# A change to a kernel

A Trainium2 kernel in raw Bass. Each change is traced through the code before it is run; then its result is given, and at the end why.

## The inputs

From the reference program:

~~~python
D_MODEL = 1024
BATCH = 1
SEQ = 256
DEPTH = 2
HEAD_DIM = 64
BRANCH_WIDTH = 256
N_HEADS_A = 4
IDX_HEADS = 4
IDX_DIM = 32
TOPK_MAX = 256
N_GROUPS_B = 4
GROUP_DIM_B = 64
CHUNK = 128
N_HEADS_C = 4
CONV_WIDTH = 3
Q_BLOCK = 128
ROPE_THETA = 10000.0
N_BRANCH = 4
N_EXPERT_GROUPS = 4
EXPERTS_PER_GROUP = 8
N_EXPERTS = N_EXPERT_GROUPS * EXPERTS_PER_GROUP
TOPK_IN_GROUP = 2
D_EXPERT = 256
MOE_BLOCK = 128
EPS = 1e-6
SPLIT_SIZES = (BRANCH_WIDTH, BRANCH_WIDTH, BRANCH_WIDTH,
               IDX_HEADS * IDX_DIM, IDX_DIM, IDX_HEADS,
               BRANCH_WIDTH, BRANCH_WIDTH,
               BRANCH_WIDTH, BRANCH_WIDTH, BRANCH_WIDTH,
               BRANCH_WIDTH, BRANCH_WIDTH, BRANCH_WIDTH,
               N_BRANCH * D_MODEL)
W_IN_COLS = sum(SPLIT_SIZES)
kernel_name = 'hybrid_gated_mixer_hmoe'
_drawn_inputs = setup_inputs
def setup_inputs(seed: int = 0) -> dict:
    key = jax.random.key(seed)
    ks = jax.random.split(key, 19)
    def nrm(k, shape, fan):
        return jax.random.normal(k, shape, jnp.float32) * fan ** -0.5
    def noise(k, shape, s):
        return jax.random.normal(k, shape, jnp.float32) * s
    return {
        'x': jax.random.normal(ks[0], (BATCH, SEQ, D_MODEL), jnp.float32),
        'positions': jnp.broadcast_to(jnp.arange(SEQ, dtype=jnp.int32), (BATCH, SEQ)),
        'norm1_g': 1.0 + noise(ks[1], (DEPTH, D_MODEL), 0.02),
        'w_in': nrm(ks[2], (DEPTH, D_MODEL, W_IN_COLS), D_MODEL),
        'sgu_ln_g': 1.0 + noise(ks[3], (DEPTH, BRANCH_WIDTH), 0.02),
        'sgu_ln_b': noise(ks[4], (DEPTH, BRANCH_WIDTH), 0.02),
        'w_spatial': nrm(ks[5], (DEPTH, N_GROUPS_B, CHUNK, CHUNK), CHUNK),
        'b_spatial': 1.0 + noise(ks[6], (DEPTH, N_GROUPS_B, CHUNK), 0.1),
        'conv_w': nrm(ks[7], (DEPTH, CONV_WIDTH, BRANCH_WIDTH), CONV_WIDTH),
        'w_branch': nrm(ks[8], (DEPTH, N_BRANCH, BRANCH_WIDTH, D_MODEL), BRANCH_WIDTH),
        'w_out': nrm(ks[9], (DEPTH, D_MODEL, D_MODEL), D_MODEL),
        'norm2_g': 1.0 + noise(ks[10], (DEPTH, D_MODEL), 0.02),
        'w_router_group': nrm(ks[11], (DEPTH, D_MODEL, N_EXPERT_GROUPS), D_MODEL),
        'b_router_group': noise(ks[12], (DEPTH, N_EXPERT_GROUPS), 0.01),
        'w_router_expert': nrm(ks[13], (DEPTH, D_MODEL, N_EXPERTS), D_MODEL),
        'b_router_expert': noise(ks[14], (DEPTH, N_EXPERTS), 0.01),
        'w_exp_gate': nrm(ks[15], (DEPTH, N_EXPERTS, D_MODEL, D_EXPERT), D_MODEL),
        'w_exp_up': nrm(ks[16], (DEPTH, N_EXPERTS, D_MODEL, D_EXPERT), D_MODEL),
        'w_exp_down': nrm(ks[17], (DEPTH, N_EXPERTS, D_EXPERT, D_MODEL), D_EXPERT),
        'norm_f_g': 1.0 + noise(ks[18], (D_MODEL,), 0.02),
    }
def setup_inputs(seed=0):
    import zlib
    import numpy as np
    out = dict(_drawn_inputs(seed))
    spreads = {}
    factors = {'sgu_ln_g': 3.628, 'sgu_ln_b': 3.573, 'b_router_group': 4.051, 'norm_f_g': 2.908}
    for name, (base, spread) in spreads.items():
        noise = np.random.default_rng([zlib.crc32(name.encode()), seed]).standard_normal(out[name].shape)
        drawn = base * np.exp(spread * noise) if base else spread * noise
        out[name] = __import__('jax').numpy.asarray(drawn.astype(out[name].dtype))
    for name, factor in factors.items():
        out[name] = (out[name] * factor).astype(out[name].dtype)
    return out
~~~

## The kernel

This version passes the check below. Parts that the changes do not touch are left out, as marked.

~~~python
import math
from contextlib import ExitStack
import numpy as np
import concourse.bass as bass
from concourse import mybir
F32 = mybir.dt.float32
F32R = mybir.dt.float32r
I32 = mybir.dt.int32
ACT = mybir.ActivationFunctionType
ALU = mybir.AluOpType
AX = mybir.AxisListType
D = 1024
T = 256
DEPTH = 2
P = 128
TT = T // P
C = D // P
BW = 256
# ... lines 19 to 22 left out
NE, NG, EG = 32, 4, 8
# ... lines 24 to 27 left out
MASKED = -1.0e30
# ... lines 29 to 37 left out
MIXER_UNITS = [("in", b[0], b[1], h)
# ... lines 39 to 47 left out
MRING = 9
UNIT = 2048
HALF = UNIT // 2
SPLITS = 4
GE = 4
GROUPS = NE // GE
# ... lines 54 to 60 stand in the diff
ACC = (7, 4, 3, 6)
# ... lines 62 to 71 stand in the diff
for _e in range(RD + 1, NE):
    if _e + 2 < NE:
        NEXT_LOADS.append(("gu", _e + 2))
    NEXT_LOADS.append(("d", _e))
def down_name(e, l):
    return DOWNS[l][(e - 1) % RD] if e else "first"
PG2, PBS, PCW, PBR = 0, C, C + 4, C + 10
NSMALL = PBR + NG + NE
PER_LAYER = dict(
# ... lines 81 to 83 left out
    conv_y=1, ln_var=1, ln_root=1, vn_dve=1, vn_done=1, sgu_mm=1, yb_done=1, yT_mm=2, yT_hi_out=4, yT_lo_out=4,
    la_mm=2, la_max=2, la_exp=2, gate_prod=8, gate_sum=6, mid_mm=2, wide_mm=4, x_mid=3,
    route_mm=2, gmax=1, gexp=1, emax=1, eexp=1, member_ok=1,
    rank_mm=1, passes_ok=1,
    pick_ok=GROUPS, wpick_ok=GROUPS, gath_mm=2 * GROUPS, gath_out=2 * GROUPS, scat_T=GROUPS, scatT_out=GROUPS,
    gu_mm=NE, silu_out=NE, hid_out=NE, hid_T=NE, hidT_out=NE, down_mm=NE, y_act=NE, y_dve=NE,
    scat_mm=4 * GROUPS - 4, x_add=4 * GROUPS, tile_mm=2)
def build(nc, x_in, positions, norm1_g, w_in, sgu_ln_g, sgu_ln_b, w_spatial, b_spatial, conv_w, w_branch,
          w_out, norm2_g, w_rg, b_rg, w_re, b_re, w_eg, w_eu, w_ed, norm_f_g, out):
    ctx = ExitStack()
    with ctx:
        def sb(name, shape, dt=F32):
            return ctx.enter_context(nc.sbuf_tensor(name, shape, dt))
        def over(name, shape, words):
            return nc.alloc_sbuf_tensor_at(name, shape, F32R, offset=arena + 4 * words)
        arena = (nc.sbuf_base + 31) // 32 * 32
# ... lines 100 to 107 stand in the diff
        hT_lo = over("hT_lo", [P, C, T], LATE + 5 * UNIT)
        yT_hi = over("yT_hi", [P, 2, 2, T], LATE + 6 * UNIT)
        yT_lo = over("yT_lo", [P, 2, 2, T], LATE + 6 * UNIT + HALF)
        hT = late[:, 4 * UNIT:5 * UNIT].rearrange("p (c t) -> p c t", c=C)
        x = sb("x", [P, TT, D])
        wide = sb("wide", [P, TT, D])
        qkr = sb("qkr", [P, TT, 512])
        first_down = sb("first_down", [P, UNIT])
        tmpP = first_down[:, 0:HALF].rearrange("p (t n) -> p t n", t=TT)
        idx = sb("idx", [P, TT, 256])
        br = sb("br", [P, 2, TT, 512])
# ... lines 119 to 134 stand in the diff
        slot_no = sb("slot_no", [P, SLOTS])
        slot_cur = sb("slot_cur", [P, SLOTS])
        slots_on = sb("slots_on", [P, SLOTS])
        desc = sb("desc", [P, EG])
        limits = sb("limits", [P, MAXPASS])
        eps_t = sb("eps_t", [P, 1])
        scal = sb("scal", [P, 64])
        g_rows = wide[0:2 * DEPTH * C, 1, 0:P]
        gT = sb("gT", [P, 2 * DEPTH * C])
        ir_bc = y_ab[:, 0, 0:T]
        npass = sb("npass", [1, 1], I32)
        bn = sb("bn", [P, TT, 6])
        wt = sb("wt", [P, TT, NE])
        rankm = sb("rankm", [P, TT, NE])
        def att(k):
            return ring[:, (MRING * 2 + k) * HALF:(MRING * 2 + k + 1) * HALF]
        qkT_a = att(0).rearrange("p (m t) -> p m t", m=4)
        zc = att(1).rearrange("p (h s) -> p h s", h=NH)
        sc = att(2).rearrange("p (h s) -> p h s", h=NH)
        pT = att(3).rearrange("p (b h q) -> p b h q", b=2, h=NH)
        uv = att(4).rearrange("p (t n) -> p t n", t=TT)
        vi = att(5)[:, 0:TT * 420].rearrange("p (t n) -> p t n", t=TT)
# ... lines 157 to 159 left out
        score_of = (mb[:, 0:P], mb[:, P:])
# ... lines 161 to 164 left out
        diag = mb[:, 0:T].rearrange("p (t s) -> p t s", t=TT)
        pick = idx[:, :, 0:P]
        wpick = idx[:, :, P:2 * P]
        hG = [b_.rearrange("p (c s) -> p c s", c=C) for b_ in
              (qkr[:, :, :].rearrange("p a n -> p (a n)"), yy[:, :, :, :].rearrange("p a t n -> p (a t n)"))]
        y_slots = [tmpP[:, :, :].rearrange("p a n -> p (a n)"), vl[:, :, :, :].rearrange("p a t n -> p (a t n)")]
        scat_r = qkr[:, :, :].rearrange("p a (i n) -> p (a i) n", i=2).rearrange("p i (t s) -> p i t s", t=TT)
        y_r = vl[:, :, :, :].rearrange("p a t n -> p (a t) n")
        brf = br[:, :, :, :].rearrange("p a b n -> p (a b n)")
        scatT = wr[:, :, :].rearrange("p c e -> p (c e)")[:, 0:2 * P].rearrange("p (t s) -> p t s", t=TT)
# ... lines 175 to 185 stand in the diff
            return ctx.enter_context(nc.semaphore(name))
# ... lines 187 to 193 stand in the diff
        layer_loaded, gain_loaded = sem("layer_loaded"), sem("gain_loaded")
        router_loaded, last_half = sem("router_loaded"), sem("last_half")
        out_stored, x_out = sem("out_stored"), sem("x_out")
        out_act, out_dve, gained = sem("out_act"), sem("out_dve"), sem("gained")
        tab, dve_c, pool_c = sem("tab"), sem("dve_c"), sem("pool_c")
        squares, root, inv_rms = sem("squares"), sem("root"), sem("inv_rms")
        hi_done, lo_done, half_used, xn_act = (
            sem("hi_done"), sem("lo_done"), sem("half_used"), sem("xn_act"))
        tr_out, diag_ok, ir_mm, gain_mm, gain_out = (
            sem("tr_out"), sem("diag_ok"), sem("ir_mm"), sem("gain_mm"), sem("gain_out"))
        xT_mm, xT_hi, xT_lo, ws_T = (
            sem("xT_mm"), sem("xT_hi"), sem("xT_lo"), sem("ws_T"))
        ws_ready, block_out, rot_i, rot_a, idx_T = (
            sem("ws_ready"), sem("block_out"), sem("rot_i"), sem("rot_a"), sem("idx_T"))
        idx_out, rel_mm, rel_out, qk_T, qk_out = (
            sem("idx_out"), sem("rel_mm"), sem("rel_out"), sem("qk_T"), sem("qk_out"))
        zc_mm, zc_out, zabs, zln, zarg = (
            sem("zc_mm"), sem("zc_out"), sem("zabs"), sem("zln"), sem("zarg"))
        zexp, pT_mm, pT_out, pv_mm, y_out = (
            sem("zexp"), sem("pT_mm"), sem("pT_out"), sem("pv_mm"), sem("y_out"))
        conv_y, ln_var, ln_root, vn_dve, vn_done = (
            sem("conv_y"), sem("ln_var"), sem("ln_root"), sem("vn_dve"), sem("vn_done"))
        sgu_mm, yb_done, yT_mm, yT_hi_out, yT_lo_out = (
            sem("sgu_mm"), sem("yb_done"), sem("yT_mm"), sem("yT_hi_out"), sem("yT_lo_out"))
        la_mm, la_max, la_exp, gate_prod, gate_sum = (
            sem("la_mm"), sem("la_max"), sem("la_exp"), sem("gate_prod"), sem("gate_sum"))
# ... lines 220 to 226 stand in the diff
        scat_T, scatT_out, gu_mm, silu_out = (
            sem("scat_T"), sem("scatT_out"), sem("gu_mm"), sem("silu_out"))
        hid_out, hid_T, hidT_out, down_mm = (
            sem("hid_out"), sem("hid_T"), sem("hidT_out"), sem("down_mm"))
        y_act, y_dve, scat_mm, x_add = sem("y_act"), sem("y_dve"), sem("scat_mm"), sem("x_add")
        tile_mm = [sem(f"tile_mm{q}") for q in range(4)]
        half_loaded = sem("half_loaded")
        x_slot, x_diff, x_pick, x_wpick, x_gath, x_hG = (
            sem("x_slot"), sem("x_diff"), sem("x_pick"), sem("x_wpick"), sem("x_gath"), sem("x_hG"))
        x_wT, x_scatT, x_load, x_gu, x_silu, x_hid = (
            sem("x_wT"), sem("x_scatT"), sem("x_load"), sem("x_gu"), sem("x_silu"), sem("x_hid"))
        x_end = sem("x_end")
        x_hT, x_hidT, x_dn, x_y, x_sc, x_sum = (
            sem("x_hT"), sem("x_hidT"), sem("x_dn"), sem("x_y"), sem("x_sc"), sem("x_sum"))
        def layer_count(layer):
            return lambda s_, v: (s_, PER_LAYER[s_.name] * layer + v)
        w_in_v = w_in.rearrange("l (c p) n -> l p c n", c=C)
        w_br_v = w_branch.rearrange("l b (k p) n -> l b p k n", p=P)
        w_out_v = w_out.rearrange("l (c p) n -> l p c n", p=P)
        w_eg_v = w_eg.rearrange("l e (p c) f -> (l e) p c f", c=C)
        w_eu_v = w_eu.rearrange("l e (p c) f -> (l e) p c f", c=C)
        w_ed_v = w_ed.rearrange("l e (p k) d -> (l e) p k d", k=2)
        def slot(s):
            return ring[:, s * UNIT:(s + 1) * UNIT]
# ... lines 251 to 261 left out
        def raw_half(v, l):
            s = stage(v // 2, l)
            return half_view(ring[:, s * UNIT + (v % 2) * HALF:s * UNIT + (v % 2 + 1) * HALF], v)
        def load_mixer_unit(sp, u, l):
            kind = MIXER_UNITS[u]
            s = stage(u, l)
            if kind[0] == "in":
                _, c0, n, h = kind
                dst = slot(s).rearrange("p (k n) -> p k n", k=4)[:, :, 0:n]
                src = w_in_v[l][:, 4 * h:4 * h + 4, c0:c0 + n]
            elif kind[0] == "branch":
                dst = slot(s).rearrange("p (k n) -> p k n", k=2)
                src = w_br_v[l][kind[1]]
            else:
                dst = slot(s).rearrange("p (k n) -> p k n", k=2)
                src = w_out_v[l][:, 2 * kind[1]:2 * kind[1] + 2, :]
            sp.dma_start(dst, src).then_inc(st_loaded[s], 16)
        AT = {"att": MRING * UNIT}
# ... lines 280 to 285 stand in the diff
            if name in LATE_AT:
                return late[:, LATE_AT[name]:LATE_AT[name] + 2 * UNIT]
            return ring[:, AT[name]:AT[name] + 2 * UNIT]
        def down_slot(e, l):
            name = down_name(e, l)
# ... lines 291 to 293 left out
                return brf
            if name in LATE_AT:
                return late[:, LATE_AT[name]:LATE_AT[name] + UNIT]
# ... lines 297 to 303 stand in the diff
            k = (e - 1) % RD
            return (d_loaded[k], 16 * (l * len(range(k + 1, NE, RD)) + (e - 1) // RD + 1))
        def gu_bank(e):
            return 2 if e >= NE - 2 else 2 + e % 2
# ... lines 308 to 311 left out
        def load_unit_halves(sp, u, l):
            _, c0, n, h = MIXER_UNITS[u]
            s = stage(u, l)
            for j, loaded in enumerate((half_loaded, st_loaded[s])):
                sp.dma_start(slot(s).rearrange("p (k n) -> p k n", k=4)[:, 2 * j:2 * j + 2, 0:n],
# ... lines 317 to 326 stand in the diff
            for k in range(2):
                sp.dma_start(down_slot(NE - 1, l)[:, D * k:D * k + D], w_ed_v[l * NE + NE - 1][:, k, :])\
                    .then_inc(halves[k], 16)
# ... lines 330 to 332 left out
        x_pair, x_down = ring[:, MRING * UNIT:(MRING + 2) * UNIT], ring[:, (MRING + 2) * UNIT:]
        inv_freq = (ROPE_THETA ** (-np.arange(0, HD, 2) / HD)).astype(np.float32)
        SMALL_LOADS = 3 + 3 * DEPTH
# ... lines 336 to 338 left out
        xg = ring[:, UNIT:2 * UNIT].rearrange("p (t d) -> p t d", t=TT)
# ... lines 340 to 366 left out
        def g1_col(l, c):
            return gT[:, C * l + c:C * l + c + 1]
        def g2_col(l, c):
            return gT[:, C * (DEPTH + l) + c:C * (DEPTH + l) + c + 1]
# ... lines 371 to 374 left out
        xp = [x[:, t, :].rearrange("p (q c) -> p c q", c=C) for t in range(TT)]
        xnp = [wide[:, t, :].rearrange("p (c q) -> p c q", c=C) for t in range(TT)]
        def bank(b, n=1):
            return ps[:, b, :] if n == 1 else ps[:, b:b + n, :]
        with nc.Block() as whole:
            @whole.tensor
            def _(pe):
                pe.wait_ge(pool_c, 2)
# ... lines 383 to 387 left out
                for l in range(DEPTH):
# ... lines 389 to 408 left out
                    def in_half(v, use, layout="natural", between=None):
# ... lines 410 to 414 left out
                        begin, end = chunks[0][0] == 0, chunks[-1][0] == C - 1
# ... lines 416 to 422 left out
                        elif layout == "transposed":
# ... lines 424 to 659 left out
                    def router_logits(t, q):
                        pe.wait_ge(*(L(xT_lo, 10), L(xT_lo, 11), L(xT_lo, 12), L(xT_lo, 13))[2 * t + q])
                        for c in range(4 * q, 4 * q + 4):
                            ins = mm(ps[:, t, 0:NG + NE], hT[:, c, P * t:P * t + P], wr[:, c, :],
                                     start=(c == 0), stop=(c == C - 1), skip_group_check=True)
# ... lines 665 to 690 left out
                    m0, m1 = member[:, 0:1, :], member[:, 1:2, :]
                    mm(ps[:, 2, 0:64], incl_T[:], member[:], start=True, stop=False, skip_group_check=True)
# ... lines 693 to 697 left out
                    def gather(g, dst_done):
                        for b in range(2):
# ... lines 700 to 702 left out
                                    ins = mm(ps[:, b, P * c:P * c + P], wide[:, t, P * cc:P * cc + P],
                                             pick[:, t, :], start=(t == 0), stop=(t == TT - 1),
                                             skip_group_check=True)
                            if dst_done is gath_mm or b == 1:
                                ins.then_inc(dst_done, 1)
                    def gate_up(w, hg, i, b, done, second_half=None):
                        w = w.rearrange("p (s c f) -> p s c f", s=2, c=C)
                        for c in range(C):
                            if c == C // 2 and second_half is not None:
                                pe.wait_ge(*second_half)
                            for j in range(4):
                                ins = mm(ps[32 * j:32 * j + 32, b, 0:P], hg[:, c, SLOTS * i:SLOTS * i + SLOTS],
                                         w[:, :, c, 64 * j:64 * j + 64], start=(c == 0), stop=(c == C - 1))
                        ins.then_inc(done, 1)
# ... lines 717 to 741 left out
                    def gate_up_expert(e):
                        pe.wait_ge(*gu_loads(e, l))
                        if e % GE == 0:
                            pe.wait_ge(*L(gath_out, 2 * (e // GE) + 1))
                        if e == NE - 2:
# ... lines 747 to 752 stand in the diff
                        if e == NE - 1:
                            pe.wait_ge(last_half, 16 * (l + 1))
                        else:
                            pe.wait_ge(*d_loads(e, l))
# ... lines 757 to 763 left out
                    def wpick_by_tiles():
                        pe.wait_ge(*L(wpick_ok, GROUPS))
                        pe.wait_ge(*L(hid_out, LASTG + 1))
                        for i in range(GE):
# ... lines 768 to 774 left out
                    def scatter_expert(e):
# ... lines 776 to 781 left out
                        for t in range(TT):
                            for q in range(4):
                                ins = mm(ps[:, ACC[q], 256 * t:256 * t + 256], scat_r[32 * q:32 * q + 32, i, t, :],
                                         y_r[32 * q:32 * q + 32, i, :], start=(i == 0 and t == 0), stop=(i == GE - 1),
                                         skip_group_check=True)
                                if i == GE - 1:
                                    ins.then_inc(tile_mm[q], 1)
                    def scatter_group(g, banks):
                        pe.wait_ge(*L(scatT_out, g + 1))
                        pe.wait_ge(*L(y_act, GE * g + GE))
                        pe.wait_ge(*L(y_dve, GE * g + GE))
# ... lines 793 to 811 left out
                    for e in range(NE):
                        g, i = e // GE, e % GE
# ... lines 814 to 831 left out
                        if e == NE // 2:
                            pe.wait_ge(*L(passes_ok, 1))
# ... lines 834 to 841 left out
                def extra_pass():
                    n = pe.snap(extra)
                    pe.wait_ge(x_pick, n + 1)
                    gather(0, x_gath)
                    pe.wait_ge(x_wpick, n + 1)
                    wpick_transposes(x_wT)
                    pe.wait_ge(x_hG, n + 1)
                    for i in range(GE):
                        pe.wait_ge(x_load, 192 * n + 48 * (i + 1))
                        gate_up(x_pair, hG[0], i, 2, x_gu)
                        pe.wait_ge(x_hid, 4 * n + i + 1)
                        for k in range(2):
                            ins = mm(ps[:, 4, SLOTS * k:SLOTS * k + SLOTS], hid[:, 0, k::2],
                                     ident[0:SLOTS, 0:SLOTS], start=True, stop=True)
                        ins.then_inc(x_hT, 1)
# ... lines 857 to 868 left out
                for l in range(DEPTH):
# ... lines 870 to 879 left out
            def _(sp):
# ... lines 881 to 887 left out
                for l in range(DEPTH):
                    L = layer_count(l)
                    for u in range(MRING, NU):
# ... lines 891 to 897 stand in the diff
                            sp.wait_ge(*L(pv_mm, 2))
                            sp.wait_ge(*L(vn_done, 1))
                        elif name == "br":
# ... lines 901 to 906 stand in the diff
                            sp.wait_ge(*L(half_used, 2 * NU - 4))
                        elif name == "lo0" or (name == "split" and kind == "g"):
                            sp.wait_ge(*L(half_used, 2 * NU - 2))
                        elif name in ("split", "lo1"):
                            sp.wait_ge(*L(half_used, 2 * NU))
                        elif name == "hT0":
                            sp.wait_ge(*L(route_mm, TT))
                        else:
                            sp.wait_ge(*L(lo_done, 2 * last_unit(name + (kind == "u"), l) + 2))
                        if kind == "d":
                            load_down(sp, e, l)
                        else:
                            load_gate_or_up(sp, "gu".index(kind), e, l)
                    for kind, e in NEXT_LOADS:
                        if kind == "gu":
                            sp.wait_ge(*L(gu_mm, e - RP + 1))
# ... lines 923 to 929 left out
                    if l + 1 < DEPTH:
                        for u in range(MRING):
                            s_ = stage(u, l + 1)
                            if s_ in DOWNS[l]:
                                last = max(e for e in range(NE) if down_name(e, l) == s_)
                                sp.wait_ge(*L(down_mm, last + 1))
                            else:
                                last = max(e for e in range(NE) if PAIRS[l][e % RP] == s_ - s_ % 2)
                                sp.wait_ge(*L(gu_mm, last + 1))
                            (load_unit_halves if u < 1 else load_mixer_unit)(sp, u, l + 1)
                    sp.wait_ge(*L(passes_ok, 1))
                    most = sp.value_load(npass[0:1, 0:1], min_val=1, max_val=MAXPASS)
                    def extra_pass(g):
                        n = sp.snap(extra)
                        for i in range(GE):
                            sp.wait_ge(x_dn, 4 * n + i + 1)
                            for part, src in enumerate((w_eg_v, w_eu_v)):
                                sp.dma_start(x_pair[:, part * UNIT:(part + 1) * UNIT]
                                             .rearrange("p (c f) -> p c f", c=C),
                                             src[l * NE + g * GE + i]).then_inc(x_load, 16)
                            sp.dma_start(x_down.rearrange("p (k d) -> p k d", k=2), w_ed_v[l * NE + g * GE + i])\
                                .then_inc(x_load, 16)
                        sp.reg_add(extra, extra, 1)
                    with sp.If(most > 1):
                        sp.wait_ge(*L(gu_mm, NE))
# ... lines 955 to 958 left out
                sp.wait_ge(*L(gu_mm, max(e for e in range(NE) if PAIRS[DEPTH - 1][e % RP] == 0) + 1))
# ... lines 960 to 969 left out
            def _(act):
                act.dma_start(pos_i[:], positions[0].rearrange("(t p) -> p t", p=P),
                              allow_slow_non_contiguous=True).then_inc(pos_loaded, 16)
                for k, src in enumerate((norm1_g, norm2_g)):
                    act.dma_start(g_rows[DEPTH * C * k:DEPTH * C * (k + 1), :],
# ... lines 975 to 977 left out
                act.wait_ge(pool_c, 1)
                preload_sqrt()
                act.wait_ge(gain_mm, 1)
                nc.scalar.activation(gT[:], ps[:, 1, 0:2 * DEPTH * C], ACT.Copy).then_inc(gain_out, 1)
                for l in range(DEPTH):
# ... lines 983 to 1182 left out
                    A(rt[:, 0:8], rt[:, 8:16], ACT.Exp).then_inc(gexp, 1)
                    act.wait_ge(*L(emax, 1))
                    A(rt[:, 16:32], rt[:, 64:80], ACT.Exp).then_inc(eexp, 1)
                    def silu_of(e):
                        act.wait_ge(*L(gu_mm, e + 1))
                        A(silu[:, e % 2, :], ps[:, gu_bank(e), 0:64], ACT.Silu).then_inc(silu_out, 1)
# ... lines 1189 to 1194 left out
                    for e in range(NE):
                        g, i = e // GE, e % GE
# ... lines 1197 to 1215 left out
                        if e == NE // 2:
                            act.wait_ge(*L(passes_ok, 1))
                            most = act.value_load(npass[0:1, 0:1], min_val=1, max_val=MAXPASS)
                    def extra_pass():
# ... lines 1220 to 1222 left out
                        for i in range(GE):
                            act.wait_ge(x_gu, 4 * n + i + 1)
# ... lines 1225 to 1228 left out
                    if l + 1 < DEPTH:
                        act.wait_ge(*L(gu_mm, NE))
# ... lines 1231 to 1239 left out
                for t in range(TT):
                    act.wait_ge(*layer_count(DEPTH - 1)(x_add, 4 * (GROUPS - 1) + 2 * t + 2))
                    square_of_x(t)
                root_of_mean(act, 2 * DEPTH)
                act.wait_ge(gained, 1)
                act.wait_ge(inv_rms, 2 * DEPTH + 1)
# ... lines 1246 to 1252 left out
            def _(pool):
                for i in range(HD // 2):
                    nc.gpsimd.memset(freq[:, i:i + 1], float(inv_freq[i]))
                for i in range(EG):
                    nc.gpsimd.memset(desc[:, i:i + 1], float(EG - i))
                nc.gpsimd.memset(eps_t[:], EPS)
# ... lines 1259 to 1266 stand in the diff
                               allow_small_or_imprecise_dtypes=True)
                nc.gpsimd.affine_select(out=ident[:], in_=ones[:], compare_op=ALU.is_equal, fill=0.0, base=0,
# ... lines 1269 to 1278 stand in the diff
                    ins.then_inc(pool_c, 1)
                    return n[0]
                def small_load(at, src, layers=slice(0, DEPTH)):
# ... lines 1282 to 1284 left out
                def layer_load(layer):
                    for k, src in enumerate((sgu_ln_g, sgu_ln_b)):
                        pool.dma_start(lnp[:, k, :], src[layer].rearrange("(o n) -> o n", o=1)
                                       .broadcast_to([P, BW])).then_inc(layer_loaded, 16)
                    pool.dma_start(ws, w_spatial[layer].rearrange("g t s -> t g s")).then_inc(layer_loaded, 16)
                def router_load(layer):
                    pool.dma_start(wr[:, :, 0:NG], w_rg[layer].rearrange("(c p) e -> p c e", c=C))\
                        .then_inc(router_loaded, 16)
                    pool.dma_start(wr[:, :, NG:], w_re[layer].rearrange("(c p) e -> p c e", c=C))\
# ... lines 1294 to 1300 left out
                for l in range(DEPTH):
                    L = layer_count(l)
                    if l > 0:
                        last = layer_count(l - 1)
                        pool.wait_ge(*last(down_mm, max(e for e in range(NE) if down_name(e, l - 1) == "lo0") + 1))
# ... lines 1306 to 1315 left out
                    for t in range(TT):
# ... lines 1317 to 1327 left out
                        pool.wait_ge(pool_c, k)
# ... lines 1329 to 1337 left out
                    for t in range(TT):
# ... lines 1339 to 1348 left out
                        pool.wait_ge(pool_c, k)
# ... lines 1350 to 1352 left out
                    if l == 0:
                        for layer_no in range(DEPTH):
# ... lines 1355 to 1358 left out
                        small_load(PG2, norm2_g.rearrange("l (p c) -> p l c", c=C))
                        small_load(PBR, b_rg.rearrange("(o l) e -> o l e", o=1).broadcast_to([P, DEPTH, NG]))
                        small_load(PBR + NG, b_re.rearrange("(o l) e -> o l e", o=1).broadcast_to([P, DEPTH, NE]))
                    pool.wait_ge(layer_loaded, 16 * 3 * (l + 1))
                    pool.wait_ge(*L(vn_dve, 1))
                    k = link(nc.gpsimd.tensor_tensor(vn[:], vn[:], lnp[:, 0:1, :].broadcast_to([P, TT, BW]),
                                                     ALU.mult))
                    pool.wait_ge(pool_c, k)
                    nc.gpsimd.tensor_tensor(vn[:], vn[:], lnp[:, 1:2, :].broadcast_to([P, TT, BW]), ALU.add)\
# ... lines 1368 to 1375 left out
                    def by_slot(ap):
                        return ap.rearrange("p (i s) -> p i s", i=GE)
                    def by_expert(ap):
                        return ap.rearrange("p (i o) -> p i o", o=1).broadcast_to([P, GE, SLOTS])
                    pool.wait_ge(*L(passes_ok, 1))
                    for g in range(GROUPS):
                        pool.wait_ge(*L(pick_ok, g + 1))
                        if g >= 1:
                            pool.wait_ge(*L(scat_T, g))
                        for t in range(TT):
# ... lines 1386 to 1391 stand in the diff
                        pool.wait_ge(x_slot, pool.snap(writes))
                        for t in range(TT):
                            ins = nc.gpsimd.tensor_tensor(by_slot(pick[:, t, :]),
                                                          by_expert(rankm[:, t, bass.ds(g * GE, GE)]),
                                                          slot_cur[:].rearrange("p (o s) -> p o s", o=1)
                                                          .broadcast_to([P, GE, SLOTS]), ALU.subtract)
                        ins.then_inc(x_diff, 1)
                        pool.wait_ge(x_pick, n + 1)
                        for t in range(TT):
                            ins = nc.gpsimd.tensor_tensor(by_slot(wpick[:, t, :]), by_slot(pick[:, t, :]),
                                                          by_expert(wt[:, t, bass.ds(g * GE, GE)]), ALU.mult)
# ... lines 1403 to 1415 left out
            def _(dve):
                V = nc.vector
                n = [0]
                def link(ins):
                    n[0] += 1
                    ins.then_inc(dve_c, 1)
                    dve.wait_ge(dve_c, n[0])
# ... lines 1423 to 1425 left out
                dve.wait_ge(pool_c, 1)
# ... lines 1427 to 1439 left out
                link(nc.vector.tensor_scalar(turn, red, math.pi, 2 * math.pi, ALU.is_gt, ALU.mult))
# ... lines 1441 to 1458 left out
                for l in range(DEPTH):
# ... lines 1460 to 1556 left out
                    def ln_stats():
                        dve.wait_ge(*L(block_out, 6))
                        for t in range(TT):
                            link(V.bn_stats(bn[:, t, :], uv[:, t, BW:]))
# ... lines 1561 to 1563 left out
                    def ln_apply():
# ... lines 1565 to 1567 left out
                        for t in range(TT):
                            ins = V.tensor_scalar(vn[:, t, :], uv[:, t, BW:], lmv[:, t, 0:1], lsd[:, t:t + 1],
                                                  ALU.subtract, ALU.mult)
                        ins.then_inc(vn_dve, 1)
                    def sgu_gate():
                        dve.wait_ge(*L(sgu_mm, 1))
                        for g in range(NG):
# ... lines 1575 to 1580 left out
                    def sparse_logits(t, banks, buf):
                        w = P * (t + 1)
                        m = mb[:, 0:P] if t == 0 else mb[:, P:]
# ... lines 1584 to 1595 left out
                    def y_evac_a(t):
# ... lines 1597 to 1601 left out
                        for r in range(2):
                            ins = V.tensor_tensor(
                                y_ab[:, t, :].rearrange("p (m r f) -> p r m f", m=2, r=2)[:, r],
                                ps[:, 7, 0:BW].rearrange("p (m r f) -> p r m f", m=2, r=2)[:, r],
# ... lines 1606 to 1648 left out
                    dve.wait_ge(*L(ws_T, 1))
                    V.tensor_tensor(wsT[:], bank(4).rearrange("p (g t) -> p g t", g=NG),
                                    incl_T[:].rearrange("p (o t) -> p o t", o=1).broadcast_to([P, NG, P]),
# ... lines 1652 to 1657 stand in the diff
                    lo(8)
                    scaled_evac(3, bdT, bank(3))
                    index_score(1)
# ... lines 1661 to 1730 left out
                    V.memset(rt[:, 96:112], -TAKEN)
# ... lines 1732 to 1734 left out
                    def mid_scaled(k):
                        t, c0 = k // 2, 4 * (k % 2)
                        g2_part = gT[:, C * (DEPTH + l) + c0:C * (DEPTH + l) + c0 + 4]\
# ... lines 1738 to 1770 left out
                    V.tensor_tensor(r3(8, NG), g_logit, bc(top_g, NG), ALU.subtract).then_inc(gmax, 1)
# ... lines 1772 to 1795 left out
                    def pick_group(g):
# ... lines 1797 to 1799 left out
                        V.tensor_tensor(pick.rearrange("p t (i s) -> p t i s", i=GE),
# ... lines 1801 to 1803 left out
                                        .broadcast_to([P, TT, GE, SLOTS]), ALU.is_equal).then_inc(pick_ok, 1)
# ... lines 1805 to 1808 left out
                    part, sum_g, sum_e = r3(144, EG), r2(164), r2(166)
# ... lines 1810 to 1824 left out
                    V.tensor_copy(npass[:], cnts[0:1, :]).then_inc(passes_ok, 1)
# ... lines 1826 to 1829 left out
                    def gather_out(g):
                        for b in range(2):
                            dve.wait_ge(*L(gath_mm, 2 * g + b + 1))
                            gather_evac(hG[g % 2], b).then_inc(gath_out, 1)
# ... lines 1834 to 1838 left out
                    def hidden_expert(e):
                        dve.wait_ge(*L(silu_out, e + 1))
                        hidden(e % 2, gu_bank(e)).then_inc(hid_out, 1)
# ... lines 1842 to 1851 left out
                    for e in range(NE):
# ... lines 1853 to 1869 left out
                        if e == NE // 2:
                            dve.wait_ge(*L(passes_ok, 1))
# ... lines 1872 to 1916 left out
                dve.wait_ge(*layer_count(DEPTH - 1)(x_add, 4 * GROUPS))
                V.tensor_tensor(xg[:, 0, :], x[:, 0, :], gain, ALU.mult).then_inc(gained, 1)
                inverse_rms(dve, link, 2 * DEPTH)
                dve.wait_ge(inv_rms, 2 * DEPTH + 1)
# ... lines 1921 to 1942 left out
~~~

## The check

Each version is built for the chip and then run in the instruction-level simulator with its race detector on. The run must end, and the outputs must be finite and agree with the reference within bounds. A version can fail by a data race, a semaphore race, a deadlock, NaN or inf, wrong values, a read of memory that it has not written, or a refusal by the build. The simulator fills memory that was never written with NaN and refuses most reads of bytes that still belong to an earlier tile. The race detector takes semaphore waits and drains, with what follows from them, as order. Queue order serves between TensorE's matmuls and transposes, except in the row-tile case below; on another engine it does not order a compute instruction's write after an earlier compute instruction's read, whatever the distance. It also counts as data races, when nothing orders them, two engines on one PSUM bank and 32-partition quadrant, reads included; two matmuls from different row tiles of one tiling mode into one bank and quadrant; and two Pool instructions in which different Q7 cores both read or both write the same 16 partitions, the cores being counted from each operand's start partition. A wait on an engine's compute instruction covers its earlier compute instructions. Most reads of SBUF or PSUM bytes last written under another tensor's name are refused, padding included.

## Change 1, to the kernel above

~~~diff
--- before.py
+++ after.py
@@ -54,7 +54,7 @@
 SLOTS = 32
 MAXPASS = T // SLOTS
 OFFSET = (0, 2)
-PAIRS = ((0, "new", "att", "split", 2, 4, 6), ("new", "att", 2, 4, 6, 0, "split"))
+PAIRS = (("new", 0, "att", "split", 2, 4, 6), ("new", "att", 2, 4, 6, 0, "split"))
 DOWNS = (("hT1", "hT0", "lo0", "lo1", 8, "yT", "att", "br"), ("att", 8, "br", "yT", "lo0", "lo1", "hT1", "hT0"))
 RP, RD = 7, 8
 LASTG = NE - GE
@@ -62,10 +62,10 @@
 XT_BANK = (2, 5, 7, 4, 3)
 XT_GROUPS = ((0,), (1, 2), (3, 4), (5, 6), (7,))
 XT_GROUP_OF = (0, 1, 1, 2, 2, 3, 3, 4)
-FIRST_LOADS = ((("g", 1), ("u", 1), ("d", 0), ("g", 2), ("u", 2), ("d", 7), ("g", 0), ("u", 0), ("g", 4), ("u", 4), ("g", 5),
+FIRST_LOADS = ((("g", 0), ("g", RP), ("d", 0), ("g", 2), ("u", 2), ("d", 7), ("g", 1), ("u", 1), ("u", 0), ("g", 4), ("u", 4), ("g", 5),
                 ("u", 5), ("d", 1), ("d", 8), ("g", 6), ("u", 6), ("d", 6), ("d", 5), ("d", 3), ("g", 3), ("u", 3),
                 ("d", 4), ("d", 2)),
-               (("g", 0), ("u", 0), ("d", 0), ("g", 1), ("u", 1), ("d", 1), ("g", 2), ("u", 2), ("g", 3), ("u", 3), ("g", 4),
+               (("g", 0), ("g", RP), ("d", 0), ("g", 1), ("u", 1), ("d", 1), ("u", 0), ("g", 2), ("u", 2), ("g", 3), ("u", 3), ("g", 4),
                 ("u", 4), ("d", 7), ("d", 3), ("d", 2), ("g", 5), ("d", 4), ("u", 5), ("d", 5), ("g", 6), ("u", 6),
                 ("d", 6), ("d", 8)))
 NEXT_LOADS = [("gu", _e) for _e in range(RP, RD + 3)]
@@ -100,8 +100,12 @@
         LATE = 12 * UNIT
         ring = sb("ring", [P, LATE])
         late = sb("late", [P, 7 * UNIT])
-        new_pair = sb("new_pair", [P, 2 * UNIT])
-        yy = sb("yy", [P, 2, TT, BW])
+        pair_corner = sb("pair_corner", [P, 3 * UNIT + 384])
+        new_pair, corner = pair_corner[:, 0:2 * UNIT], pair_corner[:, 2 * UNIT:]
+        masks = corner[:, 0:512].rearrange("p (k s) -> p k s", k=2)
+        yy = corner[:, 512:1536].rearrange("p (a t n) -> p a t n", a=2, t=TT)
+        mb = corner[:, 1536:1920]
+        wsT = corner[:, 1920:2432].rearrange("p (g s) -> p g s", g=NG)
         split_hi = over("split_hi", [P, SPLITS, HALF], LATE)
         split_lo = over("split_lo", [P, SPLITS, HALF], LATE + 2 * UNIT)
         hT_hi = over("hT_hi", [P, C, T], LATE + 4 * UNIT)
@@ -119,16 +123,13 @@
         y_ab, y_c = yy[:, 0], yy[:, 1]
         vl = first_down[:, HALF:].rearrange("p (k t n) -> p k t n", k=2, t=TT)
         vc, lnp = vl[:, 0], vl[:, 1]
-        mb = sb("mb", [P, 384])
         small_all = sb("small_all", [P, DEPTH, NSMALL])
         ws = y_c.rearrange("p t n -> p (t n)").rearrange("p (g s) -> p g s", g=NG)
-        wsT = sb("wsT", [P, NG, P])
         wr = sb("wr", [P, C, NG + NE])
         ident = sb("ident", [P, P])
         ones = sb("ones", [P, P])
         incl_T = sb("incl_T", [P, P])
-        mask_a = sb("mask_a", [P, 2 * P])
-        mask_c = sb("mask_c", [P, 2 * P])
+        mask_a, mask_c = masks[:, 0], masks[:, 1]
         cos_a, sin_a = sb("cos_a", [P, TT, HD]), sb("sin_a", [P, TT, HD])
         cos_i, sin_i = sb("cos_i", [P, TT, ID]), sb("sin_i", [P, TT, ID])
         pos_i = sb("pos_i", [P, TT], I32)
@@ -175,11 +176,11 @@
         hid = wsT[:, :, :].rearrange("p g s -> p (g s)")[0:SLOTS, :].rearrange("p (a f) -> p a f", a=2)
         silu = mb[:, 0:128].rearrange("p (a f) -> p a f", a=2)
         hidT = mb[:, 128:256].rearrange("p (a k s) -> p a k s", a=2, k=2)
-        yyf = yy[:, :, :, :].rearrange("p a t n -> p (a t n)")
-        rl = yyf[:, 512:512 + TT * 36].rearrange("p (t e) -> p t e", t=TT)
-        member = yyf[:, 640:704].rearrange("p (t e) -> p t e", t=TT)
-        prod32 = yyf[:, 704:768].rearrange("p (t g e) -> p t g e", t=TT, g=NG)
-        rt = yyf[:, 768:1024]
+        routing = wsT[:, :, :].rearrange("p g s -> p (g s)")
+        rl = routing[:, 128:128 + TT * 36].rearrange("p (t e) -> p t e", t=TT)
+        member = routing[:, 200:264].rearrange("p (t e) -> p t e", t=TT)
+        prod32 = routing[:, 264:328].rearrange("p (t g e) -> p t g e", t=TT, g=NG)
+        rt = routing[:, 328:512]
         cnts = scal[:, 56:57]
         ps = ctx.enter_context(nc.psum_tensor("ps", [P, 8, 512], F32))
         def sem(name):
@@ -187,7 +188,7 @@
         st_loaded = [sem(f"st_loaded{i}") for i in range(MRING)]
         gu_loaded = [sem(f"gu_loaded{i}") for i in range(RP)]
         d_loaded = [sem(f"d_loaded{i}") for i in range(RD)]
-        first_loaded = sem("first_loaded")
+        first_loaded, corner_loaded = sem("first_loaded"), sem("corner_loaded")
         x_loaded1 = sem("x_loaded1")
         x_loaded, pos_loaded, g1_loaded, once_loaded = (sem("x_loaded"), sem("pos_loaded"), sem("g1_loaded"),
                                                         sem("once_loaded"))
@@ -220,7 +221,7 @@
         mid_mm, x_mid, route_mm, gmax = sem("mid_mm"), sem("x_mid"), sem("route_mm"), sem("gmax")
         gexp, emax, eexp, member_ok, rank_mm = (
             sem("gexp"), sem("emax"), sem("eexp"), sem("member_ok"), sem("rank_mm"))
-        passes_ok = sem("passes_ok")
+        passes_ok, masks_ok = sem("passes_ok"), sem("masks_ok")
         wide_mm = sem("wide_mm")
         pick_ok, wpick_ok, gath_mm, gath_out = (
             sem("pick_ok"), sem("wpick_ok"), sem("gath_mm"), sem("gath_out"))
@@ -280,6 +281,8 @@
         AT.update({s_: s_ * UNIT for s_ in range(MRING)})
         LATE_AT = {"split": 0, "lo0": 2 * UNIT, "lo1": 3 * UNIT, "hT0": 4 * UNIT, "hT1": 5 * UNIT, "yT": 6 * UNIT}
         def pair_slot(e, l):
+            if e == 0:
+                return pair_corner[:, UNIT:3 * UNIT]
             name = PAIRS[l][e % RP]
             if name == "new":
                 return new_pair[:]
@@ -297,7 +300,10 @@
             at = (MRING + 2) * UNIT if name == "att" else AT[name]
             return ring[:, at:at + UNIT]
         def gu_loads(e, l):
-            return (gu_loaded[e % RP], 32 * (l * len(range(e % RP, NE, RP)) + e // RP + 1))
+            loads = 32 * (l * len(range(e % RP, NE, RP)) + e // RP + 1)
+            if e % RP == 0:
+                loads -= 32 * l + (32 if e else 16)
+            return (gu_loaded[e % RP], loads)
         def d_loads(e, l):
             if e == 0:
                 return (first_loaded, 16 * (l + 1))
@@ -317,10 +323,11 @@
                              w_in_v[l][:, 4 * h + 2 * j:4 * h + 2 * j + 2, c0:c0 + n]).then_inc(loaded, 16)
         def load_gate_or_up(sp, part, e, l):
             w = pair_slot(e, l)[:, part * UNIT:(part + 1) * UNIT]
+            early = (part, e) in ((1, 0), (0, RP))
             sp.dma_start(w.rearrange("p (c f) -> p c f", c=C), (w_eg_v, w_eu_v)[part][l * NE + e])\
-                .then_inc(gu_loaded[e % RP], 16)
+                .then_inc(corner_loaded if early else gu_loaded[e % RP], 16)
         def load_gate_up(sp, e, l):
-            for part in range(2):
+            for part in range(1 if e == RP else 0, 2):
                 load_gate_or_up(sp, part, e, l)
         def load_last_down(sp, l):
             halves = (last_half, d_loads(NE - 1, l)[0])
@@ -747,6 +754,8 @@
                             pe.wait_ge(*L(scatT_out, GROUPS))
                         if e == NE - 1:
                             pe.wait_ge(*L(hid_out, e))
+                        if e in (0, RP):
+                            pe.wait_ge(corner_loaded, 32 * (l + 1))
                         gate_up(pair_slot(e, l), hG[e // GE % 2], e % GE, gu_bank(e), gu_mm,
                                 L(gath_out, 2 * (e // GE) + 2) if e % GE == 0 else None)
                     def down_expert(e):
@@ -891,7 +900,7 @@
                         sp.wait_ge(*L(lo_done, 2 * (u - MRING + 1)))
                         load_mixer_unit(sp, u, l)
                     for kind, e in FIRST_LOADS[l]:
-                        name = down_name(e, l) if kind == "d" else PAIRS[l][e]
+                        name = down_name(e, l) if kind == "d" else "yy" if (kind, e) == ("u", 0) else PAIRS[l][e % RP]
                         if name == "new":
                             pass
                         elif name == "first":
@@ -901,6 +910,8 @@
                             sp.wait_ge(*L(gate_prod, 8))
                         elif name == "att":
                             sp.wait_ge(*L(pv_mm, 4))
+                        elif name == "yy":
+                            sp.wait_ge(*L(yT_mm, 2))
                         elif name == "hT1":
                             sp.wait_ge(*L(half_used, 2 * NU - 8))
                         elif name == "yT":
@@ -1259,8 +1270,7 @@
                 nc.gpsimd.memset(slots_on[:], float(SLOTS))
                 for i in range(MAXPASS):
                     nc.gpsimd.memset(limits[:, i:i + 1], float(SLOTS * i) if i else -1.0)
-                nc.gpsimd.memset(mask_a[:], 0.0)
-                nc.gpsimd.memset(mask_c[:], 0.0)
+                nc.gpsimd.memset(masks[:], 0.0)
                 nc.gpsimd.memset(ones[:], 1.0).then_inc(pool_c, 1)
                 pool.wait_ge(pool_c, 1)
                 nc.gpsimd.iota(slot_no[:], pattern=[[1, SLOTS]], base=1, channel_multiplier=0,
@@ -1269,10 +1279,12 @@
                                         pattern=[[-1, P]], channel_multiplier=1)
                 nc.gpsimd.affine_select(out=incl_T[:], in_=ones[:], compare_op=ALU.is_ge, fill=0.0, base=0,
                                         pattern=[[1, P]], channel_multiplier=-1)
-                nc.gpsimd.affine_select(out=mask_a[:, P:], in_=mask_a[:, P:], compare_op=ALU.is_ge, fill=MASKED,
-                                        base=0, pattern=[[-1, P]], channel_multiplier=1)
-                nc.gpsimd.affine_select(out=mask_c[:, P:], in_=mask_c[:, P:], compare_op=ALU.is_gt, fill=MASKED,
-                                        base=0, pattern=[[-1, P]], channel_multiplier=1).then_inc(pool_c, 1)
+                def mask_columns():
+                    nc.gpsimd.affine_select(out=mask_a[:, P:], in_=mask_a[:, P:], compare_op=ALU.is_ge, fill=MASKED,
+                                            base=0, pattern=[[-1, P]], channel_multiplier=1)
+                    return nc.gpsimd.affine_select(out=mask_c[:, P:], in_=mask_c[:, P:], compare_op=ALU.is_gt,
+                                                   fill=MASKED, base=0, pattern=[[-1, P]], channel_multiplier=1)
+                mask_columns().then_inc(pool_c, 1)
                 n = [2]
                 def link(ins):
                     n[0] += 1
@@ -1386,6 +1398,11 @@
                             ins = nc.gpsimd.tensor_tensor(by_slot(wpick[:, t, :]), by_slot(pick[:, t, :]),
                                                           by_expert(wt[:, t, GE * g:GE * g + GE]), ALU.mult)
                         ins.then_inc(wpick_ok, 1)
+                        if g == 0 and l + 1 < DEPTH:
+                            pool.wait_ge(*L(gu_mm, 1))
+                            k = link(nc.gpsimd.memset(masks[:], 0.0))
+                            pool.wait_ge(pool_c, k)
+                            mask_columns().then_inc(masks_ok, 1)
                     most = pool.value_load(npass[0:1, 0:1], min_val=1, max_val=MAXPASS)
                     def extra_pass(g):
                         n = pool.snap(extra)
@@ -1652,6 +1669,8 @@
                                     ALU.mult).then_inc(ws_ready, 1)
                     lo(6)
                     scaled_evac(2, qkT_c[:, 2:4, :], bank(1))
+                    if l:
+                        dve.wait_ge(masks_ok, l)
                     index_score(0)
                     lo(7)
                     top_rounds(0, 4)
~~~

### Trace

1. Hunks in order.
- `PAIRS[0]`: "new" and slot 0 swap places.
- `FIRST_LOADS`: starts with `("g", 0), ("g", RP)`; `("u", 0)` comes later.
- `pair_corner` [P, 6528 words] holds `new_pair` (words 0..4096) and `corner` (4096..6528), with `masks`, `yy`, `mb`, `wsT` inside `corner`.
- `mb`, `wsT`, `mask_a`, `mask_c` lose their own tensors.
- `rl`, `member`, `prod32`, `rt` move from `yy` into `wsT` (`routing`).
- New semaphores `corner_loaded` and `masks_ok`.
- `pair_slot(0)` is `pair_corner[:, UNIT:3*UNIT]`.
- `gu_loads` counts change for `e % RP == 0`.
- The "u" load of expert 0 and the "g" load of expert 7 increment `corner_loaded`; `load_gate_up(7)` loads only "u".
- PE waits `corner_loaded >= 32*(l+1)` for e = 0 and 7.
- SP waits `L(yT_mm, 2)` before `("u", 0)`.
- Pool: one memset of `masks`, `mask_columns()`, and a rebuild of the masks after `gu_mm` 1.
- DVE waits `masks_ok` before `index_score(0)` for l > 0.

2. Layout in words. In `corner`: `masks` 0..512, `yy` 512..1536, `mb` 1536..1920, `wsT` 1920..2432; 2432 = UNIT + 384. Expert 0's gate lands at `pair_corner` 2048..4096, the upper half of `new_pair`. Its up part lands at 4096..6144, which is `corner` 0..2048: all of `masks`, `yy`, `mb`, and `wsT` words 0..128. Space before: 4096 + 1024 + 384 + 512 + 256 + 256 = 6528 words; after: 6528. SBUF does not grow. All views share the name `pair_corner`, so no read crosses a tensor name.

3. Is `rt` wide enough? It shrinks from 256 to 184 columns (328..512). The printed uses reach `rt[:, 96:112]`, `r3(144, EG)` (to 160) and `r2(166)` (to 168), all inside. The other uses are left out. `routing` 128..512 lies beyond the DMA's end at word 128.

4. `gu_loaded[0]` per layer: g0 gives 16; u7 gives 16; experts 14, 21, 28 give 32 each; the sum is 128. Formula at l=0: e=0: 32−16 = 16; e=7: 64−32 = 32; e=14: 96−32 = 64; e=28: 160−32 = 128. At l=1: e=0: 192−48 = 144; e=7: 224−64 = 160; e=28: 320−64 = 256. The counts agree. u7 is issued after `L(gu_mm, e - RP + 1)` = `gu_mm` 1, which follows PE's wait for 16, so g0 is the only DMA in flight for that wait. u7 overwrites 2048..4096 only after expert 0's matmuls completed. `corner_loaded` receives g7 and u0, 32 a layer, and is waited on only at the full 32.

5. Slot 0 in layer 0 now serves experts 1, 8, 15, 22, 29. `last_unit(name + (kind == "u"), l)` and `last = max(...)` both read `PAIRS`, so they follow the swap. In layer 1, `g7` writes 0..2048 with `pass`; the last reader is expert 28 of layer 0, and SP has passed `lo_done` waits of layer 1, behind PE's layer-0 stream. No conflict appears.

6. Does `L(yT_mm, 2)` close the mixer's readers of `corner` 0..2048? `yT_mm` is PE's transposes of the branch outputs in `yy`. These need `y_ab` and the SGU result, hence the attention that read `masks` and `mb`, and the `sgu_mm` reads of `wsT`. In layer 0 SP has also passed `L(pv_mm, 4)` ("att", g2) and `L(gate_prod, 8)` ("br", d7). In layer 1 it has passed `pv_mm` 4 ("att", g1). The transposes themselves are left out. The printed lines show no open reader here.

7. The reverse question: what writes `corner` 0..2048 while expert 0's up weights sit there?
- `hG[1]` is `yy`. `gather_out(1)` writes it, and PE reads the weights in `gate_up_expert(0)`. If gather 1 follows `gate_up(0)` on PE, `gath_mm` 3 covers it. The loop order (814 to 831) is left out.
- `silu = mb[:, 0:128]`: `silu_of(0)` waits `L(gu_mm, 1)`, and `done` sits on the last matmul. The Trainium skill, "PSUM — Partial Sum Buffer", states that matmuls start and complete in program order. Closed.
- `hidT` in `mb` and `hid` slot 0 follow `silu_out`, so they come after `gu_mm` 1.
- The Pool memset waits `L(gu_mm, 1)`, and `pool_c` separates it from the selects. Each Q7 core keeps its own 16 partitions.

8. Do the rebuilt masks survive? Masks are 0..512; `hG[1]`, `silu`, `hidT` start at 512 or later. `masks_ok` rises once, in layer 0, and DVE waits for 1 in layer 1. Whether `mask_c` is read before `index_score(0)` depends on lines left out; `scaled_evac(2, qkT_c...)` just before shows the c logits are not yet complete. Pool's wait on `gu_mm` 1 stands after `wpick_ok` 1 and before `pick_ok` 2; `gate_up(0)` needs neither, so no cycle forms.

9. The moved routing state against `hid`. `hid = wsT[...][0:SLOTS, :]` viewed `p (a f)` with a=2 spans all 512 words on partitions 0..31: slot 0 is words 0..256, slot 1 is 256..512. It now overlaps `rl` (128..200), `member` (200..264), `prod32` and `rt`. Writers before reads: `rl`, `member`, `rt` are written in the routing phase over SGU data already consumed by `sgu_mm`. `hidden(0)` writes slot 0 after `silu_out` 1, which follows `gu_mm` 1, `gath_out` 1, `pick_ok` 1.
- PE reads `member` in the rank matmuls, before the gather and `gate_up(0)`; `gu_mm` 1 covers them.
- ACT reads `rt` for `gexp`, `eexp`; `silu_out` covers them.
- DVE's own reads of `rl`, `member`, `prod32`, `rt` need a wait on those reads or on a later DVE instruction, or an explicit drain. `pick_ok` 1 covers DVE work before `pick_group(0)`.

10. Is there DVE routing work after `pick_group(0)`? The order in the file is `pick_group` (1796), left-out 1805 to 1808, then `part, sum_g, sum_e = r3(144, EG), r2(164), r2(166)`, the weights, and `npass` with `passes_ok`. So the weight computation may follow the first pick. It writes and reads `rt` 144..168 (`routing` 472..496, `hid` slot 1) and may read `member` or `rl`. Pool waits `L(passes_ok, 1)` before any `wpick`; `passes_ok` is incremented by the last DVE instruction of that block and covers the earlier ones. `hidden(0)` is ordered behind it if PE passes `wpick_ok` 1 before `gate_up(0)`, or if a `link` on `dve_c` stands after the last such read. DVE's printed wait on `passes_ok` comes only at `e == NE // 2`. `link` makes DVE wait on its own instruction, and `cnts` must be complete before `tensor_copy(npass, cnts)` reads it, which needs such a wait after the weight and count work. That wait covers the earlier `rt` and `member` reads. The lines themselves are left out. Later groups use `rankm` and `wt`, separate tensors, so no values are lost.

11. Operands. Pool memset and selects act on SBUF fp32; the DMA view `p (c f)` of 2048 words gives c=8, f=256. `member` starts at word 200, element-aligned, and the matmul reads 64 contiguous columns. All are legal.

12. Weighing. The semaphore counts match, no space is added, and every printed overlap has a closing wait. The riskiest new access is the `("u", 0)` DMA over `masks`, `yy`, `mb` and the head of `wsT`, closed by `sp.wait_ge(*L(yT_mm, 2))` before it and by `gu_mm` 1 after it. Open but unproven are a data race between gather 1's write of `yy` and expert 0's weights, and one between `hidden(0)` and DVE routing reads. No printed line makes either certain, so the forecast is a pass.

Verdict before the run: it passes the check (chance of passing: 57 in 100).

### Result

The version passed the check. It also gave the right result on a Trainium2 chip.

## Why change 1 passed

A near version read memory that it had not written, or went out of bounds:

~~~text
RuntimeError: Attempt to read data for sbuf tensor first_pair_50 (id: 14) accessed memory that's potentially conflicting with
  - new_pair (line 96, 
~~~

From that version to this one (the hunks that bear on the fault; 3 others are left out):

~~~diff
--- before.py
+++ after.py
@@ -101,12 +101,10 @@
         ring = sb("ring", [P, LATE])
         late = sb("late", [P, 7 * UNIT])
-        new_pair = sb("new_pair", [P, 2 * UNIT])
-        masks = sb("masks", [P, 2, 2 * P])
-        yy = sb("yy", [P, 2, TT, BW])
-        mb = sb("mb", [P, 384])
-        wsT = sb("wsT", [P, NG, P])
-        CORNER = LATE + 9 * UNIT
-        corner = nc.alloc_sbuf_tensor_at("corner", [P, UNIT], F32, offset=arena + 4 * CORNER)
-        first_pair = nc.alloc_sbuf_tensor_at("first_pair", [P, 2, 2 * UNIT], F32, offset=arena + 4 * (LATE + 7 * UNIT))
+        pair_corner = sb("pair_corner", [P, 3 * UNIT + 384])
+        new_pair, corner = pair_corner[:, 0:2 * UNIT], pair_corner[:, 2 * UNIT:]
+        masks = corner[:, 0:512].rearrange("p (k s) -> p k s", k=2)
+        yy = corner[:, 512:1536].rearrange("p (a t n) -> p a t n", a=2, t=TT)
+        mb = corner[:, 1536:1920]
+        wsT = corner[:, 1920:2432].rearrange("p (g s) -> p g s", g=NG)
         split_hi = over("split_hi", [P, SPLITS, HALF], LATE)
         split_lo = over("split_lo", [P, SPLITS, HALF], LATE + 2 * UNIT)
@@ -284,4 +282,6 @@
         LATE_AT = {"split": 0, "lo0": 2 * UNIT, "lo1": 3 * UNIT, "hT0": 4 * UNIT, "hT1": 5 * UNIT, "yT": 6 * UNIT}
         def pair_slot(e, l):
+            if e == 0:
+                return pair_corner[:, UNIT:3 * UNIT]
             name = PAIRS[l][e % RP]
             if name == "new":
@@ -323,11 +323,10 @@
                              w_in_v[l][:, 4 * h + 2 * j:4 * h + 2 * j + 2, c0:c0 + n]).then_inc(loaded, 16)
         def load_gate_or_up(sp, part, e, l):
-            in_corner = (part, e) == (1, 0)
-            w = corner[:] if in_corner else pair_slot(e, l)[:, part * UNIT:(part + 1) * UNIT]
-            early = part == 1 and e in (0, RP)
+            w = pair_slot(e, l)[:, part * UNIT:(part + 1) * UNIT]
+            early = (part, e) in ((1, 0), (0, RP))
             sp.dma_start(w.rearrange("p (c f) -> p c f", c=C), (w_eg_v, w_eu_v)[part][l * NE + e])\
                 .then_inc(corner_loaded if early else gu_loaded[e % RP], 16)
         def load_gate_up(sp, e, l):
-            for part in range(1 if e == RP else 2):
+            for part in range(1 if e == RP else 0, 2):
                 load_gate_or_up(sp, part, e, l)
         def load_last_down(sp, l):
@@ -758,6 +757,5 @@
                         if e in (0, RP):
                             pe.wait_ge(corner_loaded, 32 * (l + 1))
-                        pair = pair_slot(e, l).rearrange("p (s n) -> p s n", s=2) if e else first_pair[:, :, 0:UNIT]
-                        gate_up(pair, hG[e // GE % 2], e % GE, gu_bank(e), gu_mm,
+                        gate_up(pair_slot(e, l), hG[e // GE % 2], e % GE, gu_bank(e), gu_mm,
                                 L(gath_out, 2 * (e // GE) + 2) if e % GE == 0 else None)
                     def down_expert(e):
~~~

The change held where expert 0's pair spans two regions. `gate_up` reads gate and up through one view, `p (s c f)`, so both must be written under the name that TensorE reads. The deciding rule comes from the check and the message, not from a skill page: most reads of bytes last written under another tensor's name are refused.

Here one tensor, `pair_corner = sb("pair_corner", [P, 3 * UNIT + 384])`, holds everything. `return pair_corner[:, UNIT:3 * UNIT]` serves the two DMAs and the matmuls alike: gate at words 2048..4096, up at 4096..6144.

The near version read `first_pair[:, :, 0:UNIT]`, an alias placed with `alloc_sbuf_tensor_at`, at words 0..2048 and 4096..6144. No printed line writes `first_pair`: the gate went into `new_pair`, the up part into `corner[:]`. The message names that pair, `first_pair_50` against `new_pair`. The message does not name the reader; the only printed read of `first_pair` is the operand passed to `gate_up` for expert 0. No run of that alias on a chip is shown.

The reuse in time is closed by waits. `sp.wait_ge(*L(yT_mm, 2))` precedes the up load over `masks`, `yy`, `mb` and 128 words of `wsT`. `pool.wait_ge(*L(gu_mm, 1))` precedes the mask rebuild, and `dve.wait_ge(masks_ok, l)` follows it. `rl` starts at `routing` word 128, just past the load's end.

The trace in hindsight. Step 2 decided it: "All views share the name `pair_corner`". The counts of step 4 recount correctly (128 a layer; 144, 160, 256 in layer 1).

Step 6 is false in "`L(gate_prod, 8)` ("br", d7)". `down_name(7, 0)` is `DOWNS[0][6]`, "att", which waits `L(pv_mm, 4)`. "br" is d8, loaded after `("u", 0)`, so SP has not passed that wait.

Steps 3, 5, 6, 7, 8 and 10 rested on left-out lines. The race detector's pass settles, for the check, the doubts on gather 1's write of `yy` against expert 0's weights and on `hidden(0)` against the routing reads. The chip run separately gave right values.

To carry over. When one matmul operand is made to span buffers that were separate, check that every DMA filling it and the read use views of one tensor. Resolve each slot name by its index before crediting a load with a wait.
